# Ordering of the RWKV chunk products on VectorE against earlier reads of a buffer that shares their memory

A Trainium2 kernel in raw Bass, reviewed for correctness before it was run.

## The reference

~~~python
import math
import jax
import jax.numpy as jnp
from jax import lax
import numpy as np
D_MODEL = 1024
BATCH = 1
SEQ = 256
DEPTH = 2
CHUNK = 64
HEAD_DIM = 64
ATTN_WIDTH = D_MODEL // 2
RWKV_WIDTH = D_MODEL - ATTN_WIDTH
N_Q_HEADS = ATTN_WIDTH // HEAD_DIM
N_KV_HEADS = 2
GQA_GROUP = N_Q_HEADS // N_KV_HEADS
KV_WIDTH = N_KV_HEADS * HEAD_DIM
WINDOW = 128
WINDOW_CHUNKS = WINDOW // CHUNK
N_RWKV_HEADS = RWKV_WIDTH // HEAD_DIM
DECAY_LORA = max(32, int(round(1.8 * D_MODEL ** 0.5 / 32)) * 32)
AAA_LORA = max(32, int(round(1.8 * D_MODEL ** 0.5 / 32)) * 32)
GATE_LORA = max(32, int(round(0.6 * D_MODEL ** 0.8 / 32)) * 32)
RWKV_LNX_EPS = 64e-5
PEER_HEADS = 8
PEER_TOPK = 16
N_SUBKEYS = 128
N_EXPERTS = N_SUBKEYS * N_SUBKEYS
PEER_HALF = 128
PEER_TOKEN_BLOCK = 128
PLE_DIM = 256
NORM_EPS = 1e-6
NEG_INF = -1e30
OFF_Q = 0
OFF_K = OFF_Q + ATTN_WIDTH
OFF_V = OFF_K + KV_WIDTH
OFF_RWKV = OFF_V + KV_WIDTH
RWKV_IN = 3 * RWKV_WIDTH + DECAY_LORA + AAA_LORA + GATE_LORA
IN_WIDTH = OFF_RWKV + RWKV_IN
kernel_name = "hybrid_swa_rwkv7_peer_block"
def _rmsnorm(x, g):
    xf = x.astype(jnp.float32)
    y = xf * lax.rsqrt(jnp.mean(xf * xf, axis=-1, keepdims=True) + NORM_EPS)
    return (y * g.astype(jnp.float32)).astype(x.dtype)
def _alibi_slopes(n):
    return 2.0 ** (-8.0 * jnp.arange(1, n + 1, dtype=jnp.float32) / n)
def _shift_chunks(a, n):
    if n == 0:
        return a
    nc = a.shape[1]
    pad = [(0, 0)] * a.ndim
    pad[1] = (n, 0)
    return jnp.pad(a, pad)[:, :nc]
def _swa_sink_attention(q, k, v, sinks):
    B, S, _ = q.shape
    nc = S // CHUNK
    q = q.reshape(B, nc, CHUNK, N_KV_HEADS, GQA_GROUP, HEAD_DIM)
    k = k.reshape(B, nc, CHUNK, N_KV_HEADS, HEAD_DIM)
    v = v.reshape(B, nc, CHUNK, N_KV_HEADS, HEAD_DIM)
    kb = jnp.concatenate([_shift_chunks(k, n) for n in range(WINDOW_CHUNKS - 1, -1, -1)], axis=2)
    vb = jnp.concatenate([_shift_chunks(v, n) for n in range(WINDOW_CHUNKS - 1, -1, -1)], axis=2)
    logits = jnp.einsum('bnqhgd,bnshd->bnhgqs', q, kb).astype(jnp.float32) * (HEAD_DIM ** -0.5)
    qi = jnp.arange(CHUNK)[:, None]
    kj = jnp.arange(WINDOW_CHUNKS * CHUNK)[None, :]
    dist = jnp.abs(qi - kj + (WINDOW_CHUNKS - 1) * CHUNK).astype(jnp.float32)
    slopes = _alibi_slopes(N_Q_HEADS).reshape(N_KV_HEADS, GQA_GROUP)
    logits = logits - slopes[:, :, None, None] * dist
    key_chunk = jnp.arange(nc)[:, None] - (WINDOW_CHUNKS - 1) + kj // CHUNK
    valid = key_chunk >= 0
    logits = jnp.where(valid[None, :, None, None, None, :], logits, NEG_INF)
    sink = jnp.broadcast_to(sinks.astype(jnp.float32).reshape(1, 1, N_KV_HEADS, GQA_GROUP, 1, 1),
                            logits.shape[:-1] + (1,))
    probs = jax.nn.softmax(jnp.concatenate([logits, sink], axis=-1), axis=-1)[..., :-1]
    out = jnp.einsum('bnhgqs,bnshd->bnqhgd', probs.astype(v.dtype), vb)
    return out.reshape(B, S, ATTN_WIDTH)
def _rwkv7_scan(r, w, k, v, a_, b_):
    B, S, H, N = r.shape
    def step(state, inp):
        rt, wt, kt, vt, at, bt = inp
        sa = jnp.einsum('bhvk,bhk->bhv', state, at)
        state = state * wt[:, :, None, :] + sa[..., None] * bt[:, :, None, :] + vt[..., None] * kt[:, :, None, :]
        y = jnp.einsum('bhvk,bhk->bhv', state, rt)
        return state, y
    xs = tuple(jnp.swapaxes(t, 0, 1) for t in (r, w, k, v, a_, b_))
    s0 = jnp.zeros((B, H, N, N), jnp.float32)
    _, ys = lax.scan(step, s0, xs)
    return jnp.swapaxes(ys, 0, 1)
def _rwkv7_mix(f, mu, w0, w_up, a0, a_up, g_up, k_k, k_a, r_k, lnx_w, lnx_b):
    B, S, _ = f.shape
    H, N = N_RWKV_HEADS, HEAD_DIM
    prev = jnp.pad(f, ((0, 0), (1, 0), (0, 0)))[:, :-1]
    f = f + (prev - f) * mu
    o1 = RWKV_WIDTH
    o2 = 2 * RWKV_WIDTH
    o3 = 3 * RWKV_WIDTH
    o4 = o3 + DECAY_LORA
    o5 = o4 + AAA_LORA
    r, k, v = f[..., :o1], f[..., o1:o2], f[..., o2:o3]
    xw, xa, xg = f[..., o3:o4], f[..., o4:o5], f[..., o5:]
    w = -jax.nn.softplus(-(w0 + jnp.tanh(xw) @ w_up)) - 0.5
    decay = jnp.exp(-jnp.exp(w.astype(jnp.float32)))
    a = jax.nn.sigmoid(a0 + xa @ a_up)
    g = jax.nn.sigmoid(xg) @ g_up
    kk = (k * k_k).astype(jnp.float32).reshape(B, S, H, N)
    kk = kk / jnp.maximum(jnp.linalg.norm(kk, axis=-1, keepdims=True), 1e-12)
    k = k * (1.0 + (a - 1.0) * k_a)
    hs = lambda t: t.astype(jnp.float32).reshape(B, S, H, N)
    rh, kh, vh, ah = hs(r), hs(k), hs(v), hs(a)
    y = _rwkv7_scan(rh, hs(decay), kh, vh, -kk, kk * ah)
    mean = jnp.mean(y, axis=-1, keepdims=True)
    var = jnp.mean(jnp.square(y - mean), axis=-1, keepdims=True)
    y = (y - mean) * lax.rsqrt(var + RWKV_LNX_EPS)
    y = y * lnx_w.astype(jnp.float32).reshape(H, N) + lnx_b.astype(jnp.float32).reshape(H, N)
    bonus = jnp.sum(rh * kh * r_k.astype(jnp.float32), axis=-1, keepdims=True)
    y = y + bonus * vh
    return (y.reshape(B, S, RWKV_WIDTH) * g.astype(jnp.float32)).astype(f.dtype)
def _peer(h, wq, keys, u_tab, v_tab):
    B, S, D = h.shape
    q = (h @ wq).reshape(B, S, PEER_HEADS, 2, PEER_HALF)
    sc = jnp.einsum('bshcd,cnd->bshcn', q, keys).astype(jnp.float32)
    top_v, top_i = lax.top_k(sc, PEER_TOPK)
    cand = (top_v[..., 0, :, None] + top_v[..., 1, None, :]).reshape(B, S, PEER_HEADS, PEER_TOPK * PEER_TOPK)
    best_v, best_c = lax.top_k(cand, PEER_TOPK)
    i1 = jnp.take_along_axis(top_i[..., 0, :], best_c // PEER_TOPK, axis=-1)
    i2 = jnp.take_along_axis(top_i[..., 1, :], best_c % PEER_TOPK, axis=-1)
    expert = i1 * N_SUBKEYS + i2
    gate = jax.nn.softmax(best_v, axis=-1).astype(h.dtype)
    nb = (B * S) // PEER_TOKEN_BLOCK
    hb = h.reshape(nb, PEER_TOKEN_BLOCK, D)
    eb = expert.reshape(nb, PEER_TOKEN_BLOCK, PEER_HEADS, PEER_TOPK)
    gb = gate.reshape(nb, PEER_TOKEN_BLOCK, PEER_HEADS, PEER_TOPK)
    def block(args):
        hx, ex, gx = args
        u = jnp.take(u_tab, ex, axis=0)
        act = jax.nn.gelu(jnp.einsum('thkd,td->thk', u, hx), approximate=False) * gx
        vv = jnp.take(v_tab, ex, axis=0)
        return jnp.einsum('thk,thkd->td', act, vv)
    out = lax.map(block, (hb, eb, gb))
    return out.reshape(B, S, D)
def setup_inputs(seed: int = 0) -> dict:
    key = jax.random.key(seed)
    ks = jax.random.split(key, 32)
    nrm = lambda i, shape, s: jax.random.normal(ks[i], shape, jnp.float32) * s
    gain = lambda i, shape: 1.0 + 0.02 * jax.random.normal(ks[i], shape, jnp.float32)
    return {
        "x": nrm(0, (BATCH, SEQ, D_MODEL), 1.0),
        "p": nrm(1, (DEPTH, BATCH, SEQ, PLE_DIM), 1.0),
        "norm_mix": gain(2, (DEPTH, D_MODEL)),
        "w_in": nrm(3, (DEPTH, D_MODEL, IN_WIDTH), D_MODEL ** -0.5),
        "b_in": nrm(4, (DEPTH, IN_WIDTH), 0.01),
        "attn_sinks": nrm(5, (DEPTH, N_Q_HEADS), 0.5),
        "attn_out_norm": gain(6, (DEPTH, ATTN_WIDTH)),
        "rwkv_mu": jax.random.uniform(ks[7], (DEPTH, RWKV_IN), jnp.float32),
        "rwkv_w0": jax.random.uniform(ks[8], (DEPTH, RWKV_WIDTH), jnp.float32, -3.0, 0.5),
        "rwkv_w_up": nrm(9, (DEPTH, DECAY_LORA, RWKV_WIDTH), 0.1),
        "rwkv_a0": nrm(10, (DEPTH, RWKV_WIDTH), 0.1),
        "rwkv_a_up": nrm(11, (DEPTH, AAA_LORA, RWKV_WIDTH), 0.5 * AAA_LORA ** -0.5),
        "rwkv_g_up": nrm(12, (DEPTH, GATE_LORA, RWKV_WIDTH), GATE_LORA ** -0.5),
        "rwkv_k_k": 0.85 + nrm(13, (DEPTH, RWKV_WIDTH), 0.02),
        "rwkv_k_a": gain(14, (DEPTH, RWKV_WIDTH)),
        "rwkv_r_k": nrm(15, (DEPTH, N_RWKV_HEADS, HEAD_DIM), 0.1),
        "rwkv_lnx_w": gain(16, (DEPTH, RWKV_WIDTH)),
        "rwkv_lnx_b": nrm(17, (DEPTH, RWKV_WIDTH), 0.01),
        "w_out": nrm(18, (DEPTH, D_MODEL, D_MODEL), D_MODEL ** -0.5),
        "norm_ffn": gain(19, (DEPTH, D_MODEL)),
        "peer_wq": nrm(20, (DEPTH, D_MODEL, PEER_HEADS * 2 * PEER_HALF), D_MODEL ** -0.5),
        "peer_keys": nrm(21, (DEPTH, 2, N_SUBKEYS, PEER_HALF), PEER_HALF ** -0.5),
        "peer_u": nrm(22, (DEPTH, N_EXPERTS, D_MODEL), D_MODEL ** -0.5),
        "peer_v": nrm(23, (DEPTH, N_EXPERTS, D_MODEL), PEER_HEADS ** -0.5),
        "norm_ple": gain(24, (DEPTH, D_MODEL)),
        "ple_proj": nrm(25, (DEPTH, PLE_DIM, D_MODEL), PLE_DIM ** -0.5),
        "ple_gate": nrm(26, (DEPTH, D_MODEL, D_MODEL), D_MODEL ** -0.5),
        "norm_final": gain(27, (D_MODEL,)),
    }
def reference(x, p, norm_mix, w_in, b_in, attn_sinks, attn_out_norm, rwkv_mu, rwkv_w0, rwkv_w_up,
              rwkv_a0, rwkv_a_up, rwkv_g_up, rwkv_k_k, rwkv_k_a, rwkv_r_k, rwkv_lnx_w, rwkv_lnx_b,
              w_out, norm_ffn, peer_wq, peer_keys, peer_u, peer_v, norm_ple, ple_proj, ple_gate,
              norm_final):
    for i in range(DEPTH):
        h = _rmsnorm(x, norm_mix[i])
        f = h @ w_in[i] + b_in[i]
        attn = _swa_sink_attention(f[..., OFF_Q:OFF_K], f[..., OFF_K:OFF_V], f[..., OFF_V:OFF_RWKV],
                                   attn_sinks[i])
        attn = _rmsnorm(attn, attn_out_norm[i])
        rw = _rwkv7_mix(f[..., OFF_RWKV:], rwkv_mu[i], rwkv_w0[i], rwkv_w_up[i], rwkv_a0[i],
                        rwkv_a_up[i], rwkv_g_up[i], rwkv_k_k[i], rwkv_k_a[i], rwkv_r_k[i],
                        rwkv_lnx_w[i], rwkv_lnx_b[i])
        x = x + jnp.concatenate([attn, rw], axis=-1) @ w_out[i]
        x = x + _peer(_rmsnorm(x, norm_ffn[i]), peer_wq[i], peer_keys[i], peer_u[i], peer_v[i])
        gate = jax.nn.sigmoid(_rmsnorm(x, norm_ple[i]) @ ple_gate[i])
        x = x + (p[i] @ ple_proj[i]) * gate
    return _rmsnorm(x, norm_final)
_drawn_inputs = setup_inputs
def setup_inputs(seed=0):
    import zlib
    import numpy as np
    out = dict(_drawn_inputs(seed))
    spreads = {}
    factors = {'rwkv_k_k': 20.391,
     'rwkv_k_a': 2.968,
     'rwkv_lnx_w': 3.107,
     'rwkv_lnx_b': 4.087,
     'norm_ple': 28.724,
     'norm_final': 9.775}
    for name, (base, spread) in spreads.items():
        noise = np.random.default_rng([zlib.crc32(name.encode()), seed]).standard_normal(out[name].shape)
        drawn = base * np.exp(spread * noise) if base else spread * noise
        out[name] = jnp.asarray(drawn.astype(out[name].dtype))
    for name, factor in factors.items():
        out[name] = (out[name] * factor).astype(out[name].dtype)
    return out
~~~

## The kernel before

This version failed with a data race:

~~~text
RaceCondition: Single-core race (core 0)
WRITE(prods_68) without proper synchronization with prior op READ(fm_67) which is DVE instruction #125, but this WRITE is only synchronized with DVE instructions through #124.
Prior Instruction I-5061 : DVE TensorScalarPtr out=[dt.float32@rkprod_77_set:[[1024, 128], [1, 256]]] in=[dt.float32@fm_67_set:[[3840, 128], [1, 256]], dt.float32@vec_54_set+76:[[712, 128], [1, 1]], dt.float32@kmod_75_set:[[1024, 128], [1, 256]]] op0=AluOpType.mult reverse0=False op1=AluOpType.mult reverse1=False apply_transpose=False is_tensor_scalar_addr=False is_scalar_tensor_tensor=True is_tensor_tensor_scan=False negate_second_output=False 
Current Instruction I-5072 : DVE TensorTensor wait:S[prod_ps]>=4 out=[dt.float32@prods_68_set+2304:[[4096, 128], [512, 4], [1, 128]]] in=[dt.float32@PS_set+1536:[[4096, 128], [1, 512]], dt.float32@cst_53_set+256:[[1616, 128], [0, 4], [1, 128]]] op=AluOpType.mult  update:S[prod_ready]++1
~~~

Parts that the change does not touch are left out, as marked.

~~~python
from contextlib import ExitStack
import numpy as np
import concourse.bass as bass
from concourse import mybir
F32 = mybir.dt.float32
F32R = mybir.dt.float32r
BF16 = mybir.dt.bfloat16
U32 = mybir.dt.uint32
ALU = mybir.AluOpType
ACT = mybir.ActivationFunctionType
AX = mybir.AxisListType
P = 128
DEPTH, SEQ, D = 2, 256, 1024
TB = SEQ // P
KT = D // P
CHUNK, HD, NH, NKV = 64, 64, 8, 2
NCHUNK = SEQ // CHUNK
EPS, LNX_EPS = 1e-6, 64e-5
EXP_MINUS_HALF = float(np.exp(-0.5))
SLOPES = [float(2.0 ** (-8.0 * (h + 1) / NH)) for h in range(NH)]
RW_TILES, IN_TILES = 15, 21
QKV_TILES, T_K, T_V = 6, 4, 5
T_LORA, T_GATE = 12, 13
PH, TOPK, NSUB = 8, 16, 128
HC = 2 * PH
SLOTS = PH * TOPK
NQ = 4
QT = NSUB // NQ
HELD = 2 * QT
GROUP = 8
NGROUPS = SEQ // GROUP
REP = 8
A_FIRST, A_SECOND, A_TOP, A_LOOP = 16, 32, 36, 40
RING, SLABW = 4, 2048
S_IN, S_LORA, S_OUT, S_WQ, S_PEER, S_PLE, S_LAST, S_ALL = 0, 11, 12, 16, 24, 152, 156, 160
S_UV, S_VV = S_PEER + HELD // 2, S_PEER + HELD // 2 + HELD
DEEP = 4
N_PRE, N_ALL = 45, 311
WQ_DVE = 4
N_EARLY = N_PRE - (HC - WQ_DVE)
POOL_WQ = HC - WQ_DVE
POOL_U = A_LOOP
POOL_ALL = POOL_WQ + POOL_U
DVE_U, DVE_V, DVE_ALL = HELD - POOL_U, 2 * NSUB - HELD, N_ALL - POOL_ALL
C_UV, C_VV = HELD, 3 * HELD
C_GMIX, C_GFFN, C_GPLE, C_BIN, C_MU = 0, 8, 16, 24, 45
C_W0, C_A0, C_KK, C_KA, C_RK, C_LNW, C_LNB, C_AN, C_SINK, C_KEYS = 60, 64, 68, 72, 76, 80, 84, 88, 92, 100
NVEC = C_KEYS + 2 * NSUB
K_ID, K_ONES, K_PMASK, K_LMASK, K_EYE, K_RESET, K_DIST0, K_DIST1, K_IOTA, K_IOTA16 = 0, 128, 256, 384, 768, 832, 1088, 1216, 1472, 1600
NCONST = 1616
LEVELS = 6
PT_BANKS, AOT_BANKS = (3, 0, 1, 2, 3, 0), (2, 3)
# ... lines 53 to 67 left out
TOK_BANKS = (2, 6, 4)
PROD_BANKS = (0, 1, 2, 3, 4, 5, 6, 7)
SCAN_ORDER = (0, 1, 2, 3, 5, 4, 7, 6)
B_SA, B_Y, B_RHS, B_ST = 0, 2, 4, 6
# ... lines 72 to 87 left out
def hybrid_encoder(nc, x, w_slabs, peer_slabs, vecs, consts, p_t, g_final, out):
    with ExitStack() as ctx:
        def sem(name):
            return ctx.enter_context(nc.semaphore(name))
# ... lines 92 to 103 left out
        M = 19424
        high = place("high", M, [DEEP, D], F32R)
        low = place("low", M + DEEP * D, [DEEP, D], F32R)
        R = M + 8192
# ... lines 108 to 126 left out
        X = (place("X0", M + 4096, [TB * NH, CHUNK]), place("X1", M + 7168, [TB * NH, CHUNK]))
        PX = place("PX", R + 9216, [TB * NH, CHUNK])
        XT = place("XT", R + 21504, [TB * NH, CHUNK])
# ... lines 130 to 149 left out
        ST = place("ST", R + 20480, [2, 4, HD])
# ... lines 151 to 154 left out
        GA = place("GA", R, [HELD, SEQ])
        WH = place("WH", R + 16384, [2, SEQ], F32R)
        WL = place("WL", R + 16896, [2, SEQ], F32R)
# ... lines 158 to 179 left out
        PS = ctx.enter_context(nc.psum_tensor("PS", [P, 8, 512], F32))
# ... lines 181 to 206 left out
        sqk_ready, kss_ps, kss_max, knorm, rn_ps, csum_ready, decay_ready = (
            sem(n) for n in ("sqk_ready", "kss_ps", "kss_max", "knorm", "rn_ps", "csum_ready", "decay_ready"))
        rk_ready, bonus_ps, bonus_ready, bkt_ready, tok_ps, tok_ready = (
            sem(n) for n in ("rk_ready", "bonus_ps", "bonus_ready", "bkt_ready", "tok_ps", "tok_ready"))
        prod_ps, prod_ready, mt_ready, m_ps, xm_ready, px_ready, xpt_ps, x_ps, x_made = (
            sem(n) for n in ("prod_ps", "prod_ready", "mt_ready", "m_ps", "xm_ready", "px_ready", "xpt_ps", "x_ps", "x_made"))
# ... lines 213 to 340 left out
        def _(act):
# ... lines 342 to 365 left out
            for L in range(DEPTH):
                V = vec[:, L]
# ... lines 368 to 587 left out
                    for j in range(RING):
                        step(i, j)
                for s in range(HELD - RING, HELD):
                    act.wait_ge(w_lo, NSUB * L + 1 + s)
                    if s < HELD - 2:
                        split_uv(s // RING, s % RING + 2, 0)
                    else:
                        act.wait_ge(part_used, c0[L] + C_UV + 2 * s + 1)
                    gelu(s, s)
                    w_after_gates(s, (s + 1) % HELD, s)
                    if s < HELD - 2:
                        split_uv(s // RING, s % RING + 2, 1)
                    elif s == HELD - 2:
                        split_vv(0, 0)
                    else:
                        split_vv(0, 1)
                        split_vv(0, 2)
                    repeat(s + NGROUPS + 2, (s + 2) % NGROUPS, s % 2)
                def late(n, i, j, more=True, again=False):
                    if isinstance(n, int) and n == QT - 1:
                        act.wait_ge(gated, NGROUPS * NQ * (L + 1))
                    split_w(n, n + 1, j + 1, C_VV - 1 + n)
                    if more:
                        split_vv(i, j + 3)
                    if again:
                        repeat(n + (HELD + NGROUPS + 2), n + 2, j % 2)
                with act.Fori(0, QT // 8 - 1) as i:
                    for j in range(8):
                        late(8 * i + j, i, j, again=True)
                for j in range(8):
                    late(QT - 8 + j, QT // 8 - 1, j, again=j < 6)
                with act.Fori(QT // 8, HELD // 8 - 1) as i:
                    for j in range(8):
                        late(8 * i + j, i, j)
                for j in range(7):
                    late(HELD - 8 + j, HELD // 8 - 1, j, j < 5)
                for k in range(4):
                    split(projection_tile(L, "ple", k))
                def early():
                    for k in range(4, 6):
                        split(projection_tile(L, "ple", k))
                norm(3 * L + 2, V[:, C_GPLE:C_GPLE + KT], early)
                for k in range(6, 10):
                    split(projection_tile(L, "ple", k))
                act.activation(ahead, minus_half, ACT.Sigmoid)
                if L < DEPTH - 1:
                    split(projection_tile(L + 1, "in", 0))
                for n in range(4):
                    if n < 3:
                        act.wait_ge(gate_ps, 3 * L + n + 1)
                    else:
                        act.wait_ge(part_used, projection_tile(L, "ple", KT + 1).count + 1)
                    act.activation(sgm[:, n // 2, (n % 2) * 512:(n % 2 + 1) * 512], PS[:, n], ACT.Sigmoid).then_inc(sgm_ready, 1)
            norm(3 * DEPTH, None)
        @block.vector
        def _(dve):
            steps = [0]
            def link(ins):
                steps[0] += 1
                ins.then_inc(dve_step, 1)
                dve.wait_ge(dve_step, steps[0])
            def split(tile):
                dve.wait_ge(part_hi, tile.count + 1)
                b = tile.count % DEEP
                dve.tensor_tensor(low[:, b], raw(tile.slab, tile.half), high[:, b].bitcast(F32), ALU.subtract).then_inc(low_dve, 1)
            def norm(r, gain, meanwhile=None):
                for tb in range(TB):
                    dve.wait_ge(rms, TB * r + tb + 1)
                    dve.tensor_scalar(xn[:, tb], xres[:, tb], rstd[:, tb:tb + 1], None, ALU.mult).then_inc(xn_ready, 1)
                if meanwhile:
                    meanwhile()
                for k in range(KT):
                    dve.wait_ge(hT_hi, KT * r + k // 2 * 2 + 2)
                    dve.scalar_tensor_tensor(hTl[:, k], PS[:, k // 2, (k % 2) * SEQ:(k % 2 + 1) * SEQ], gain[:, k:k + 1],
                                             hTh[:, k].bitcast(F32), ALU.mult, ALU.subtract).then_inc(hT_lo, 1)
            def bc(col, n):
                return col.unsqueeze(2).broadcast_to([P, col.shape[1], n])
            for L in range(DEPTH):
                V = vec[:, L]
                def early():
                    if L:
                        split(projection_tile(L, "in", 1))
                    else:
                        for k in range(2):
                            split(projection_tile(L, "in", k))
                        dve.wait_ge(in_v, 16)
                norm(3 * L, V[:, C_GMIX:C_GMIX + KT], early)
                for k in range(2, 4):
                    split(projection_tile(L, "in", k))
                if L == 0:
                    dve.wait_ge(p_hi, 1)
                    dve.tensor_tensor(pTl[:], praw[:], pTh[:].bitcast(F32), ALU.subtract).then_inc(p_lo, 1)
                    dve.wait_ge(in_c2, 16)
                    dve.tensor_copy(iota_half[:], iota)
                dve.tensor_scalar(bq8, V[:, C_BIN:C_BIN + T_K], HD ** -0.5, None, ALU.mult).then_inc(bq_ready, 1)
                dve.memset(fpad[:, :, 0:1], 0.0).then_inc(dve_step, 1)
                steps[0] += 1
                dve.wait_ge(dve_step, steps[0])
                sinks = V[:, C_SINK:C_SINK + NH]
                def logits(tb, h0, h1, banks):
                    nk = P * (tb + 1)
                    dist = cst[:, K_DIST1:K_DIST1 + nk] if tb else cst[:, K_DIST0:K_DIST0 + nk]
                    for h in range(h0, h1):
                        at, per = (h - h0) * nk, 512 // nk
                        src = PS[:, banks[(h - h0) // per], at % 512:at % 512 + nk]
                        ins = dve.scalar_tensor_tensor((lg1 if tb else lg0)[:, h], dist, -SLOPES[h], src, ALU.mult, ALU.add)
                    ins.then_inc(lg_made, 1)
                def maxima(tb):
                    c = slice(tb * NH, (tb + 1) * NH)
                    link(dve.tensor_reduce(amax[:, c], (lg1 if tb else lg0)[:], AX.X, ALU.max))
                    link(dve.tensor_tensor(amax[:, c], amax[:, c], sinks, ALU.max))
                    dve.tensor_scalar(anm[:, c], amax[:, c], -1.0, None, ALU.mult)
                    dve.tensor_tensor(asink[:, c], sinks, amax[:, c], ALU.subtract).then_inc(nm_ready, 1)
                for m in range(IN_TILES):
                    if m + 4 < IN_TILES:
                        split(projection_tile(L, "in", m + 4))
                    if m < QKV_TILES:
                        continue
                    n = m - QKV_TILES
                    dve.wait_ge(in_evac, IN_TILES * L + m + 1)
                    link(dve.tensor_tensor(fm[:, n], fpad[:, n, 0:SEQ], fpad[:, n, 1:SEQ + 1], ALU.subtract))
                    ins = dve.scalar_tensor_tensor(fm[:, n], fm[:, n], V[:, C_MU + n:C_MU + n + 1], fpad[:, n, 1:SEQ + 1], ALU.mult, ALU.add)
                    if m == IN_TILES - 1:
                        ins.then_inc(mixed, 1)
                    if m == 8:
                        dve.wait_ge(sc_ps, 3 * L + 1)
                        logits(0, 0, NH, (1, 2))
                        dve.wait_ge(lg_made, 3 * L + 1)
                        maxima(0)
                    elif m == 9:
                        dve.wait_ge(sc_ps, 3 * L + 2)
                        logits(1, 0, 4, (3, 0))
                    elif m == 10:
                        dve.wait_ge(sc_ps, 3 * L + 3)
                        logits(1, 4, NH, (1, 2))
                        dve.wait_ge(lg_made, 3 * (L + 1))
                        maxima(1)
                    elif m == 16:
                        for tb in range(TB):
                            c = slice(tb * NH, (tb + 1) * NH)
                            dve.wait_ge(p_ready, TB * L + tb + 1)
                            link(dve.tensor_tensor(aden[:, c], arow[:, c], asink[:, c], ALU.add))
                            link(dve.reciprocal(aden[:, c], aden[:, c]))
                            dve.wait_ge(pv_ps, TB * L + tb + 1)
                            dve.tensor_tensor(ao[:, tb].rearrange("p (h d) -> p h d", h=NH),
                                              PS[:, 1 + tb].rearrange("p (h d) -> p h d", h=NH),
                                              bc(aden[:, c], HD), ALU.mult).then_inc(ao_ready, 1)
                    elif m == 18:
                        dve.wait_ge(ao_ssq, TB * (L + 1))
                        dve.tensor_scalar(assq, assq, 1.0 / 512, EPS, ALU.mult, ALU.add).then_inc(ao_ms, 1)
                        dve.wait_ge(ao_rms, L + 1)
                        for tb in range(TB):
                            ins = dve.tensor_scalar(ao[:, tb], ao[:, tb], arstd[:, tb:tb + 1], None, ALU.mult)
                        ins.then_inc(ao_normed, 1)
                for t in range(4):
                    ins = dve.tensor_scalar(kk[:, t], fm[:, 4 + t], V[:, C_KK + t:C_KK + t + 1], None, ALU.mult)
                link(ins)
                dve.tensor_tensor(sqk[:], kk[:], kk[:], ALU.mult).then_inc(sqk_ready, 1)
                dve.memset(wedge[:, :, :, 0:1], 1.0)
                for k in range(4):
                    dve.wait_ge(yTa_hi, 4 * L + k // 2 * 2 + 2)
                    ins = dve.scalar_tensor_tensor(hTl[:, k], PS[:, AOT_BANKS[k // 2], (k % 2) * SEQ:(k % 2 + 1) * SEQ], V[:, C_AN + k:C_AN + k + 1],
                                                   hTh[:, k].bitcast(F32), ALU.mult, ALU.subtract)
                ins.then_inc(yTa_ready, 1)
                dve.wait_ge(kss_ps, L + 1)
                dve.tensor_scalar(knrm, PS[:, 6, 0:TB * NH], 1e-24, None, ALU.max).then_inc(kss_max, 1)
                dve.wait_ge(gates_ready, 2 * L + 1)
                for t in range(4):
                    ins = dve.tensor_tensor_scan(csum[:, t], cst[:, K_RESET:K_RESET + SEQ], sw[:, t], 0.0, ALU.mult, ALU.add)
                ins.then_inc(csum_ready, 1)
                dve.wait_ge(gates_ready, 2 * L + 2)
                for t in range(4):
                    ins = dve.tensor_scalar(kmod[:, t], avec[:, t], 1.0, V[:, C_KA + t:C_KA + t + 1], ALU.subtract, ALU.mult)
                link(ins)
                dve.scalar_tensor_tensor(kmod[:], kmod[:], 1.0, fm[:, 4:8], ALU.add, ALU.mult)
                dve.wait_ge(rn_ps, L + 1)
                link(dve.tensor_tensor(kk[:], kk[:], PS[:, 6:8].rearrange("p a (b c) -> p (a b) c", b=2), ALU.mult))
                link(dve.tensor_tensor(bvec[:], kk[:], avec[:], ALU.mult))
                dve.wait_ge(decay_ready, 2 * (L + 1))
                halves = lambda t: t[:].rearrange("p a (b c s) -> p (a b) c s", b=TB, c=2)
                edges = wedge[:].rearrange("p t (b c) s -> p (t b) c s", b=TB)
                dve.tensor_tensor(bt[:], bvec[:], winv[:], ALU.mult)
                dve.tensor_tensor(kt[:], kmod[:], winv[:], ALU.mult).then_inc(bkt_ready, 1)
                arv = ar[:].rearrange("p a b q (c s) -> p (a b) q c s", c=2)
                dve.scalar_tensor_tensor(arv[:, :, 0], halves(kk), -1.0, edges[:, :, :, 0:CHUNK], ALU.mult, ALU.mult)
                dve.tensor_tensor(arv[:, :, 1], fm[:, 0:4].rearrange("p a (b c s) -> p (a b) c s", b=TB, c=2), edges[:, :, :, 1:], ALU.mult).then_inc(bkt_ready, 1)
                for t in range(4):
                    ins = dve.scalar_tensor_tensor(rkprod[:, t], fm[:, t], V[:, C_RK + t:C_RK + t + 1], kmod[:, t], ALU.mult, ALU.mult)
                ins.then_inc(rk_ready, 1)
                pm = cst[:, K_PMASK:K_PMASK + 2 * CHUNK].unsqueeze(1).broadcast_to([P, 4, 2 * CHUNK])
                eye = cst[:, K_EYE:K_EYE + CHUNK].unsqueeze(1).broadcast_to([P, 4, CHUNK])
                four = lambda a: a.rearrange("p (a b) -> p a b", a=4)
                def first_inverse(g):
                    dve.wait_ge(mt_ready, 12 * L + g + 1)
                    dve.tensor_tensor(XT[:, 4 * g:4 * g + 4], Mt[0][:, 4 * g:4 * g + 4], eye, ALU.add).then_inc(xm_ready, 1)
                def product(n):
                    dve.wait_ge(prod_ps, 8 * L + n + 1)
                    s, q = 8 * (n // 2 % 2) + n % 2, n // 4
                    dve.tensor_tensor(prods[:, s:s + 7:2, 2 * q:2 * q + 2].rearrange("p s j b -> p s (j b)"),
                                      PS[:, PROD_BANKS[n]].rearrange("p (s b) -> p s b", s=4), pm, ALU.mult).then_inc(prod_ready, 1)
                for n in range(4):
                    product(n)
                first_inverse(0)
                first_inverse(1)
                dve.wait_ge(bonus_ps, L + 1)
                dve.tensor_tensor(bonus_v[:], PS[:, 6:8].rearrange("p a (b c) -> p (a b) c", b=2), fm[:, 8:12], ALU.mult).then_inc(bonus_ready, 1)
                first_inverse(2)
                first_inverse(3)
                for n in range(4, 8):
                    product(n)
                for lv in range(1, LEVELS):
                    for g in range(4):
                        gs = slice(4 * g, 4 * g + 4)
                        dve.wait_ge(xpt_ps, 4 * ((LEVELS - 1) * L + lv - 1) + g + 1)
                        dve.tensor_tensor(XT[:, gs], XT[:, gs], four(PS[:, g, 0:4 * CHUNK]), ALU.add).then_inc(xm_ready, 1)
                    if 2 <= lv < LEVELS - 1:
                        split(projection_tile(L, "out", lv - 2))
                def group_norm(c, part):
                    cs = slice(4 * c, 4 * c + 4)
                    y4, yc4, ysq4 = (v[:, c // 2, (c % 2) * 256:(c % 2 + 1) * 256].rearrange("p (h d) -> p h d", h=4) for v in (ytok, yc, ysq))
                    if part == 0:
                        dve.wait_ge(y_ready, NCHUNK * L + c + 1)
                        link(dve.tensor_reduce(gmean[:, cs], y4, AX.X, ALU.add))
                        link(dve.tensor_scalar(gmean[:, cs], gmean[:, cs], -1.0 / HD, None, ALU.mult))
                        dve.tensor_tensor(yc4, y4, bc(gmean[:, cs], HD), ALU.add).then_inc(yc_ready, 1)
                    elif part == 1:
                        dve.wait_ge(ysq_ready, NCHUNK * L + c + 1)
                        link(dve.tensor_reduce(gvar[:, cs], ysq4, AX.X, ALU.add))
                        dve.tensor_scalar(gvar[:, cs], gvar[:, cs], LNX_EPS, None, ALU.add).then_inc(yv_ready, 1)
                    else:
                        dve.wait_ge(ystd, NCHUNK * L + c + 1)
                        link(dve.reciprocal(gvar[:, cs], gvar[:, cs]))
                        dve.tensor_tensor(yc4, yc4, bc(gvar[:, cs], HD), ALU.mult).then_inc(yn_ready, 1)
                dve.wait_ge(wend_ready, L + 1)
                for c in range(NCHUNK):
                    dve.wait_ge(rhs_ps, 2 * (NCHUNK * L + c + 1))
                    dve.tensor_copy(rhs[:].rearrange("p (a b) d -> p a (b d)", a=2), PS[:, B_RHS:B_RHS + 2, 0:128]).then_inc(rhs_ready, 1)
                    if c == 0:
                        split(projection_tile(L, "out", LEVELS - 3))
                    if c >= 1:
                        group_norm(c - 1, 0)
                    if c >= 2:
                        group_norm(c - 2, 1)
                    if c == NCHUNK - 1:
                        break
                    dve.wait_ge(st_ps, 2 * ((NCHUNK - 1) * L + c + 1))
                    pairs = lambda v: v.rearrange("p (a b) d -> p a b d", a=2)
                    state = pairs(ST[:, c % 2])
                    gain = PS[:, B_ST:B_ST + 2, 0:128].rearrange("p a (b d) -> p a b d", b=2)
                    decay = wend[:, c].rearrange("p (a b) -> p a b", a=2).unsqueeze(3).broadcast_to([P, 2, 2, HD])
                    if c:
                        link(dve.tensor_tensor(state, pairs(ST[:, (c - 1) % 2]), gain, ALU.add))
                        dve.tensor_tensor(state, state, decay, ALU.mult).then_inc(st_ready, 1)
                    else:
                        dve.tensor_tensor(state, gain, decay, ALU.mult).then_inc(st_ready, 1)
                group_norm(0, 2)
                group_norm(2, 1)
                group_norm(1, 2)
                group_norm(3, 0)
                group_norm(2, 2)
                group_norm(3, 1)
                group_norm(3, 2)
                split(projection_tile(L, "out", 4))
                for k in range(5, KT - 1):
                    split(projection_tile(L, "out", k))
                dve.wait_ge(yT_ps, 2 * (L + 1))
                dve.wait_ge(g_ready, L + 1)
                for n in range(2):
                    ts = slice(2 * n, 2 * n + 2)
                    for t in range(2 * n, 2 * n + 2):
                        ins = dve.tensor_scalar(ytmp[:, t].rearrange("p (b c s) -> p b c s", b=TB, c=2),
                                                PS[:, 4:6, t * P:(t + 1) * P].rearrange("p c (b s) -> p b c s", b=TB),
                                                V[:, C_LNW + t:C_LNW + t + 1], V[:, C_LNB + t:C_LNB + t + 1], ALU.mult, ALU.add)
                    link(ins)
                    link(dve.tensor_tensor(ytmp[:, ts], ytmp[:, ts], bonus_v[:, ts], ALU.add))
                    dve.tensor_tensor(ytmp[:, ts], ytmp[:, ts], gT[:, ts], ALU.mult).then_inc(yg_ready, 1)
                for n in range(2):
                    dve.wait_ge(yTr_hi, 2 * L + n + 1)
                    ks = slice(4 + 2 * n, 6 + 2 * n)
                    dve.tensor_tensor(hTl[:, ks], ytmp[:, 2 * n:2 * n + 2], hTh[:, ks].bitcast(F32), ALU.subtract).then_inc(yTr_ready, 1)
                split(projection_tile(L, "out", KT - 1))
                for k in range(2):
                    split(projection_tile(L, "wq", k))
                for n in range(4):
                    s = slice((n % 2) * 512, (n % 2 + 1) * 512)
                    if n < 3:
                        dve.wait_ge(out_ps, 3 * L + n + 1)
                    else:
                        dve.wait_ge(part_used, projection_tile(L, "out", KT - 1).count + 1)
                    ins = dve.tensor_tensor(xres[:, n // 2, s], xres[:, n // 2, s], PS[:, n], ALU.add)
                    if n % 2:
                        ins.then_inc(x_ready, 1)
                dve.wait_ge(x_ready, TB * (3 * L + 1))
                norm(3 * L + 1, V[:, C_GFFN:C_GFFN + KT], lambda: split(projection_tile(L, "wq", 2)))
                split(projection_tile(L, "wq", 3))
                def split_tile(count, j, place, half):
                    dve.wait_ge(part_hi, c0[L] + 1 + count)
                    b = (c0[L] + j) % DEEP
                    dve.tensor_tensor(low[:, b], ring[:, place, half * D:(half + 1) * D], high[:, b].bitcast(F32), ALU.subtract).then_inc(low_dve, 1)
                def top16(rows, values, vals, idx):
                    first, second = slice(0, 8), slice(8, 16)
                    for r in range(rows):
                        ins = dve.max(vals(r, first), values(r))
                    link(ins)
                    for r in range(rows):
                        dve.max_index(idx(r, first), vals(r, first), values(r))
                        ins = dve.match_replace(values(r), vals(r, first), values(r), -3.0e38)
                    link(ins)
                    for r in range(rows):
                        ins = dve.max(vals(r, second), values(r))
                    link(ins)
                    for r in range(rows):
                        ins = dve.max_index(idx(r, second), vals(r, second), values(r))
                    link(ins)
                for m0 in range(0, HC, 4):
                    dve.wait_ge(psc_ready, HC * L + m0 + 4)
                    part = lambda r: sc[:, r // 4, m0 + r % 4]
                    top16(TB * 4, part, lambda r, k: topv[:, r // 4, m0 + r % 4, k], lambda r, k: topi[:, r // 4, m0 + r % 4, k])
                for tb in range(TB):
                    link(dve.tensor_copy(topf[:], topi[:, tb]))
                    tv = topv[:, tb].rearrange("p (h c) k -> p h c k", c=2)
                    tf = topf[:].rearrange("p (h c) k -> p h c k", c=2)
                    link(dve.tensor_tensor(cand[:].rearrange("p h (a b) -> p h a b", a=TOPK),
                                           tv[:, :, 0].unsqueeze(3).broadcast_to([P, PH, TOPK, TOPK]),
                                           tv[:, :, 1].unsqueeze(2).broadcast_to([P, PH, TOPK, TOPK]), ALU.add))
                    top16(PH, lambda r: cand[:, r], lambda r, k: bestv[:, r, k], lambda r, k: bestc[:, r, k])
                    s3 = slot[:, 2, tb].rearrange("p (a b) -> p a b", a=PH)
                    dve.tensor_tensor(s3, bestv[:], bestv[:, :, 0:1].broadcast_to([P, PH, TOPK]), ALU.subtract).then_inc(bd_ready, 1)
                    bflat = bestc[:].rearrange("p a b -> p (a b)")
                    dve.tensor_scalar(bestd[:, 0], bflat, 4, None, ALU.logical_shift_right)
                    link(dve.tensor_scalar(bestd[:, 1], bflat, 15, None, ALU.bitwise_and))
                    link(dve.tensor_copy(bestf[:].rearrange("p c a b -> p c (a b)"), bestd[:]))
                    for c in range(2):
                        link(dve.tensor_tensor(onehot[:], bestf[:, c].unsqueeze(3).broadcast_to([P, PH, TOPK, TOPK]),
                                               iota16.unsqueeze(1).unsqueeze(1).broadcast_to([P, PH, TOPK, TOPK]), ALU.is_equal))
                        link(dve.tensor_tensor(picked[:], onehot[:], tf[:, :, c].unsqueeze(2).broadcast_to([P, PH, TOPK, TOPK]), ALU.mult))
                        link(dve.tensor_reduce(slot[:, c, tb].rearrange("p (a b) -> p a b", a=PH), picked[:], AX.X, ALU.add))
                    dve.wait_ge(bexp_ready, TB * L + tb + 1)
                    link(dve.tensor_reduce(gsum, s3, AX.X, ALU.add))
                    link(dve.reciprocal(gsum, gsum))
                    dve.tensor_tensor(s3, s3, bc(gsum, TOPK), ALU.mult).then_inc(slot_ready, 1)
                dve.wait_ge(slot_T, L + 1)
                link(dve.tensor_copy(decoded[:, 2], gate_T[:]))
                link(dve.tensor_tensor(gate_rest[:], gate_T[:], decoded[:, 2], ALU.subtract))
                link(dve.tensor_copy(decoded[:, 3], gate_rest[:]))
                dve.tensor_tensor(decoded[:, 4], gate_rest[:], decoded[:, 3], ALU.subtract).then_inc(parts_made, 1)
                g0 = NGROUPS * NQ * L
                def one_hots(g, b, chunk):
                    if L or not isinstance(g, int) or g > 1:
                        dve.wait_ge(spread_ps, g0 - 1 + g)
                    dve.wait_ge(repeated, g0 + 1 + g)
                    iotas = iota_half[:].rearrange("p (a c) -> p a c", c=REP)
                    dve.tensor_tensor(is_i2[:, b].rearrange("p t (a c) -> p t a c", c=REP),
                                      iotas[:, QT // REP * chunk:QT // REP * (chunk + 1)].unsqueeze(1).broadcast_to([P, GROUP, QT // REP, REP]),
                                      repeats[:, b, 1].unsqueeze(2).broadcast_to([P, GROUP, QT // REP, REP]), ALU.is_equal).then_inc(is_i2_made, 1)
                    dve.tensor_tensor(hot1[:, b].rearrange("p t (a c) -> p t a c", c=REP),
                                      iotas.unsqueeze(1).broadcast_to([P, GROUP, NSUB // REP, REP]),
                                      repeats[:, b, 0].unsqueeze(2).broadcast_to([P, GROUP, NSUB // REP, REP]), ALU.is_equal)
                    dve.wait_ge(is_i2_made, g0 + 1 + g)
                    dve.tensor_tensor(hot2[:, b].rearrange("p q t (a c) -> p q t a c", c=REP),
                                      is_i2[:, b].rearrange("p t (a c) -> p t a c", c=REP).unsqueeze(1).broadcast_to([P, 3, GROUP, QT // REP, REP]),
                                      repeats[:, b, 2:5].unsqueeze(3).broadcast_to([P, 3, GROUP, QT // REP, REP]), ALU.mult).then_inc(hots_made, 1)
                def apply_gates(g, group, b, chunk):
                    dve.wait_ge(spread_ps, g0 + 1 + g)
                    acts = GA[:, chunk % 2 * QT:chunk % 2 * QT + QT, bass.ds(GROUP * group, GROUP)]
                    dve.tensor_tensor(acts, acts, PS[:, 4 + b, 0:GROUP * QT].rearrange("p (t i) -> p i t", t=GROUP), ALU.mult).then_inc(gated, 1)
                def split_w(s, place, j):
                    dve.wait_ge(w_hi, NSUB * L + 1 + s)
                    dve.tensor_tensor(WL[:, j % 2:j % 2 + 1], GA[:, bass.ds(place, 1)], WH[:, j % 2:j % 2 + 1].bitcast(F32), ALU.subtract).then_inc(w_lo, 1)
                def split_uv(s, j):
                    split_tile(2 * s + C_UV, 2 * j, j % RING, 0)
                    split_tile(2 * s + (C_UV + 1), 2 * j + 1, j % RING, 1)
                def split_vv(n, j):
                    split_tile(n + C_VV, j, j // 2 % RING, j % 2)
                def split_u(e):
                    split_tile(e, e, e // 2 % RING, e % 2)
                one_hots(0, 0, 0)
                for e in range(POOL_U, POOL_U + 2):
                    split_u(e)
                dve.wait_ge(ga_ready, NSUB * L + QT)
                def first_chunk(g, b, last=False):
                    one_hots(g + 1, (b + 1) % 2, int(last))
                    apply_gates(g, g, b, 0)
                for e in range(A_LOOP, HELD):
                    if e < HELD - 2:
                        split_u(e + 2)
                    for g in spreads_after(e):
                        first_chunk(g, g % 2, g == NGROUPS - 1)
                split_uv(0, 0)
                split_w(0, 0, 0)
                def step(s, j, group, chunk, last=False):
                    one_hots(s + (NGROUPS + 1), (j + 1) % 2, chunk + last)
                    split_uv(s + 1, j + 1)
                    apply_gates(s + NGROUPS, group, j % 2, chunk)
                    split_w(s + 1, s + 1, j + 1)
                for chunk in (1, 2):
                    s0 = QT * (chunk - 1)
                    dve.wait_ge(ga_ready, NSUB * L + QT * (chunk + 1))
                    with dve.Fori(0, QT // RING - 1) as i:
                        for j in range(RING):
                            step(RING * i + (j + s0), j, RING * i + j, chunk)
# ... lines 989 to 1048 left out
        def _(pe):
# ... lines 1050 to 1100 left out
            for L in range(DEPTH):
                V = vec[:, L]
# ... lines 1103 to 1218 left out
                pe.wait_ge(tok_ready, 3 * L + 2)
                pe.wait_ge(rk_ready, L + 1)
                for n in range(2):
                    ins = mm(PS[:, 6 + n], ones2, rkprod[:, 2 * n:2 * n + 2].rearrange("p a b -> p (a b)"), start=True, stop=True)
# ... lines 1223 to 1431 left out
def lay_out(a):
    f = np.float32
    A, RW = 768, 1824
# ... lines 1435 to 1477 left out
def kernel(**inputs):
# ... lines 1479 to 1482 left out
    for name, v in lay_out(inputs).items():
        v = np.ascontiguousarray(v)
        arrays[f"in_{name}"] = v
        args.append(nc.dram_tensor(f"in_{name}", v.shape, mybir.dt.from_np(v.dtype), kind="ExternalInput").ap())
    out = nc.dram_tensor("out", (P, TB, D), F32, kind="ExternalOutput").ap()
# ... lines 1488 to 1491 left out
~~~

## The change

The RWKV stage reuses SBUF heavily, and the chunk product buffer `prods` shares bytes with the mixed feature buffer `fm`. VectorE computes `rkprod` from `fm` and `kmod`, then masks the TensorE products out of PSUM into `prods`. The change makes VectorE wait on its own `rk_ready` before the first `product(n)`, so the reads of `fm` are complete before any product is stored. TensorE's start on the products stays tied to `bkt_ready`, not to `rkprod`.

~~~diff
--- before.py
+++ after.py
@@ -784,8 +784,9 @@
                     dve.wait_ge(prod_ps, 8 * L + n + 1)
                     s, q = 8 * (n // 2 % 2) + n % 2, n // 4
                     dve.tensor_tensor(prods[:, s:s + 7:2, 2 * q:2 * q + 2].rearrange("p s j b -> p s (j b)"),
                                       PS[:, PROD_BANKS[n]].rearrange("p (s b) -> p s b", s=4), pm, ALU.mult).then_inc(prod_ready, 1)
+                dve.wait_ge(rk_ready, L + 1)
                 for n in range(4):
                     product(n)
                 first_inverse(0)
                 first_inverse(1)
~~~

## The check

The check is the build for the chip, then a run in the instruction-level simulator with its race detector on. The run must end, and the outputs must be finite and agree with the reference within bounds. The ways it can end:

A. it passes
B. a data race: two accesses to the same memory (SBUF, PSUM or DRAM) that nothing orders, a PSUM bank conflict among them
C. a semaphore race: a wait that different increments can meet, or an increment or clear that is not ordered with a wait and can change what the wait sees
D. deadlock or hang: instructions wait on each other for ever, whether the build finds the cycle, the simulator stops, or the run times out
E. NaN or inf turns up in an output or on the way
F. wrong values: finite, but they differ from the reference by more than the check allows
G. a read of memory that was never written or still holds another tile's data, or an access out of bounds
H. the build refuses the kernel: no space, an operand or instruction that the hardware rules do not allow, or a check of the builder such as low-precision accumulation
I. the chip stops the program with an error

## The review, before the run

**The reported overlap.** The failing write is `product(3)`, which gives `s = 8*(1%2)+1 = 9, q = 0`. It writes slots 9, 11, 13 and 15 of `prods`, 256 floats per slot, which matches the offset 2304.

The earlier read is `rkprod` with t=0 (vec offset 76 = `C_RK`), which reads `fm[:, 0]`. `product(2)` writes slots 8, 10, 12 and 14 and was not reported, although t=1..3 were equally unordered. If `fm[:, 0]` lay in slot 9, 11 or 13, then `fm[:, 1]` would fall in a slot of `product(2)`. So the overlap is slot 15 with `fm[:, 0]`, and later `fm` rows lie beyond `prods`.

**Does the wait cover it?** The old write knew VectorE through #124. That is consistent with the chain through the second `bkt_ready`, TensorE and `prod_ps`. Instructions #125 to #128 are the four `rkprod` operations, and `ins.then_inc(rk_ready, 1)` sits on the last of them.

`dve.wait_ge(rk_ready, L + 1)` therefore orders VectorE through #128. It stands before both product loops, so `product(7)`, which writes the other half of slot 15, is covered too. The Trainium skill page on VectorE says the pipeline drain alone does not make a same-engine read-after-write safe; for this write after a read a semaphore is likewise the right tool.

**Counts.** `rk_ready` rises once per layer, to 1 and then 2. The waits are for 1 and 2, on VectorE and in `pe.wait_ge(rk_ready, L + 1)`. VectorE issues the increment before its own wait, so no cycle arises. There is one incrementing instruction per layer, so the wait cannot be met by another increment.

**Other users of slot 15.** `arv[:, :, 1]` reads `fm[:, 0:4]` as #124, which was already ordered. `bonus_v` reads `fm[:, 8:12]`, outside the overlap. In layer 1, `fm[:, 0]` is rewritten only after VectorE has waited for `yT_ps` and `out_ps`, which follow the scan that consumes `prods`.

**Downstream of the products.** `prod_ready` implies, with or without the new wait, that `rkprod` has finished. Any engine that overwrites `kmod` or `fm` after waiting on `prod_ready` has that order. A writer that depends only on `bkt_ready`, such as the token evacuation, does not.

**Possible deadlock.** Products 0 to 3 fill q=0 of all sixteen slots, so the `mt_ready` waits in `first_inverse` need only them. Bonus uses banks 6 and 7 before products 6 and 7, and VectorE reads bonus before `product(6)`. The visible order is consistent.

**Same-engine order elsewhere.**
- XT updates pass through `xm_ready`, TensorE and `xpt_ps`.
- State updates use `link`, `st_ready` and `rhs_ps`.
- `hot2` waits for `is_i2_made`.
- In `top16`, `match_replace` writes `values(r)` just after `max_index` reads it, with no `link`. The two use the same tensor and pattern, unlike the reported alias; this remains a small doubt.

**X over `low`.** X0 is `low[0]` and X1 is `low[3]`. If counts run on from 21 input tiles and `N_ALL = 311`, "out" tile 3 has count 24 in layer 0 and 335 in layer 1. It then lands in `low[0]` and `low[3]`. Tiles 0 to 2 land in 1, 2, 3 and then in 0, 1, 2.

That fits one X buffer per layer, with tile 3 deferred to `if c == 0:` behind `rhs_ps`. Whether TensorE has finished with X by then depends on lines not shown.

**Numerics and build.** No operand, shape, dtype or arithmetic changes. Consecutive waits already occur, as in `yT_ps` followed by `g_ready`, so the extra wait should build.

**Least trusted place.** The hidden memory map after this point deserves the least trust: buffers over `kmod`, `low` and the token area. The earlier run stopped in layer 0 at the first race and proved nothing later.

Chances: A 0.69, B 0.19, C 0.02, D 0.02, E 0.01, F 0.04, G 0.01, H 0.01, I 0.01.

Forecast: A.

## The result

The version passed the check. It also gave the right result on a Trainium2 chip.

## Why

**The reported pair.** The two runs differ by one line, `dve.wait_ge(rk_ready, L + 1)` before the first product loop. Without it the detector stopped in layer 0; with it the run ends and the outputs agree. Those runs decide that this wait removes the reported race and that the detector finds none after it.

The report can be placed by counting. The write waits on `prod_ps` for 4, which is `8 * L + n + 1` with L=0 and n=3. Its offset 2304 is 9 × 256, the `s = 9, q = 0` of `product(3)`. The read takes its scalar from `vec` at 76, `C_RK` with t=0, so it is the first `rkprod` instruction, #125.

The instruction just before it in code order is the one that writes `arv[:, :, 1]` and ends in `.then_inc(bkt_ready, 1)`. The old order through #124 thus fits a chain from that increment through TensorE to `prod_ps`. The `rkprod` instructions come after it, so the chain does not carry them.

**Why the wait is enough.** `ins.then_inc(rk_ready, 1)` hangs on the last of the four `rkprod` instructions, #128. The detector accepts that increment for the reported read, three instructions earlier. In the printed lines `rk_ready` rises once per layer, so no other printed increment can reach its value early.

Products 4 to 7 had a second cover. They follow `dve.wait_ge(bonus_ps, L + 1)`. TensorE waits on `rk_ready` before the matmuls that read `rkprod` into banks 6 and 7. If `bonus_ps` is raised after those matmuls, these products were ordered after `rkprod` in the old version too. The raising line is left out.

**Slips that could have broken it** (none run):
- A wait placed after the first product loop would have left `product(3)` unordered.
- A wait for a constant 1 would have been met at once in layer 1 by layer 0's increment.
- An increment on the first `rkprod` instruction would have left the other three without a signal. TensorE, which reads all four rows of `rkprod` after its own wait on `rk_ready`, would have lost that signal for three of them. Whether any of the three instructions overlaps a product depends on the placements of `prods`, `fm`, `kmod` and `rkprod`, which are left out.

**No deadlock.** On VectorE the increment stands before the wait, and the four instructions under it wait for no product. TensorE also waits on `rk_ready`, but nothing printed between the `bkt_ready` increment and the `rk_ready` increment makes VectorE wait for TensorE.

**`X` over `low`.** `X0` at `M + 4096` is `low[0]`; `X1` at `M + 7168` is `low[3]`. If tiles count on from 21 input tiles with 311 per layer, "out" tiles 0 to 2 go to slots 1, 2, 3 in layer 0 and to 0, 1, 2 in layer 1. That leaves `low[0]` free in the first and `low[3]` in the second. Tile 3 goes to the remaining slot and is split only at `if c == 0:`, after a wait on `rhs_ps`. Splitting it before the last level instead would write over that slot while the levels may still use it (not run).

**Not settled.** The exact overlap of `fm` with `prods` rests on left-out placements; slot 15 against `fm[:, 0]` is the aligned reading that fits the report. The text does not show why the detector accepts `match_replace` directly after `max_index` on the same values yet refuses the `prods` write after the `fm` read. It also does not show whether the old version would have given a wrong result on a chip.

## On a chip

A simulator pass does not by itself prove the engine timing of the chip; here one right result on a Trainium2 chip is also reported. The Trainium skill's "VectorE: DVE Perf Modes" measures stale same-engine read-after-write without a semaphore, but measures no write after a read like this one. Whether the unordered `prods` write ever does harm on the chip therefore rests on nothing shown.

## The review in hindsight

The forecast was right. The deciding step was "`dve.wait_ge(rk_ready, L + 1)` therefore orders VectorE through #128", reached by tying #124 to the second `bkt_ready` increment and finding the `rk_ready` increment on the last of the four `rkprod` instructions. Checking that the count rises once per layer closed the second trip.

Two points could be tighter. The review says the wait stands before both loops, "so `product(7)`, which writes the other half of slot 15, is covered too". That is true, but products 4 to 7 already stood behind `dve.wait_ge(bonus_ps, L + 1)`, which through `pe.wait_ge(rk_ready, L + 1)` most likely gave the same order. Naming it would have shown that products 4 to 7 most likely did not need the new line.

The statement that the overlap "is slot 15 with `fm[:, 0]`" also assumes buffers aligned to slots. The report fits that reading but does not prove it.

The doubt about `match_replace` after `max_index` was fairly kept small, and the passing run reported nothing there.

## What to carry to other kernels

When two buffers share bytes, list the last reads and writes of the old buffer and check that each write of the new one that overlaps them is ordered behind their completion by a wait or an explicit drain, even on one engine such as VectorE. On the first engine, a chain through another engine covers at most the instruction that carries the increment that began it and what precedes that instruction; instructions issued later there stay outside that chain. If a semaphore already marks the end of those reads, a wait on it with the per-layer count can close the race without a new semaphore.
